# A change to a kernel

A Trainium2 kernel in Tile for eight cores. Each change is traced through the code before it is run; then its result is given, and at the end why.

## The inputs

From the reference program:

~~~python
D_MODEL = 1024
BATCH = 1
SEQ = 1024
DEPTH = 2
HEAD_DIM = 64
ROPE_THETA = 10000.0
EPS = 1e-6
N_MIXERS = 2
DIL_GROUPS = ((128, 1), (512, 4), (2048, 16))
N_DIL_GROUPS = len(DIL_GROUPS)
DIL_HEADS = D_MODEL // HEAD_DIM
DIL_WIDTH = DIL_HEADS * HEAD_DIM
DIL_IN = 3 * N_DIL_GROUPS * DIL_WIDTH + DIL_WIDTH
DIFF_HEADS = D_MODEL // HEAD_DIM // 2
DIFF_QK_DIM = HEAD_DIM
DIFF_V_DIM = 2 * HEAD_DIM
DIFF_WIDTH = DIFF_HEADS * DIFF_V_DIM
DIFF_QK_WIDTH = 2 * DIFF_HEADS * DIFF_QK_DIM
DIFF_IN = 2 * DIFF_QK_WIDTH + 2 * DIFF_WIDTH
Q_BLOCK = 128
N_DIL_LAYERS = (DEPTH + 1) // 2
N_DIFF_LAYERS = DEPTH // 2
kernel_name = "hybrid_dilated_diff_attention_trunk"
_drawn_inputs = setup_float32
def setup_float32(seed: int = 0) -> dict:
    key = jax.random.key(0)
    ks = jax.random.split(key, 12)
    f32 = jnp.float32
    x = jax.random.normal(ks[0], (BATCH, SEQ, D_MODEL), f32)
    norm_pre = 1.0 + 0.05 * jax.random.normal(ks[1], (DEPTH, D_MODEL), f32)
    norm_post = 1.0 + 0.05 * jax.random.normal(ks[2], (DEPTH, D_MODEL), f32)
    dil_w_in = jax.random.normal(ks[3], (N_DIL_LAYERS, D_MODEL, DIL_IN), f32) * D_MODEL ** -0.5
    dil_w_out = jax.random.normal(ks[4], (N_DIL_LAYERS, DIL_WIDTH, D_MODEL), f32) * DIL_WIDTH ** -0.5
    diff_w_in = jax.random.normal(ks[5], (N_DIFF_LAYERS, D_MODEL, DIFF_IN), f32) * D_MODEL ** -0.5
    diff_w_out = jax.random.normal(ks[6], (N_DIFF_LAYERS, DIFF_WIDTH, D_MODEL), f32) * DIFF_WIDTH ** -0.5
    diff_lambda_q1 = 0.1 * jax.random.normal(ks[7], (N_DIFF_LAYERS, DIFF_QK_DIM), f32)
    diff_lambda_k1 = 0.1 * jax.random.normal(ks[8], (N_DIFF_LAYERS, DIFF_QK_DIM), f32)
    diff_lambda_q2 = 0.1 * jax.random.normal(ks[9], (N_DIFF_LAYERS, DIFF_QK_DIM), f32)
    diff_lambda_k2 = 0.1 * jax.random.normal(ks[10], (N_DIFF_LAYERS, DIFF_QK_DIM), f32)
    diff_subln = 1.0 + 0.05 * jax.random.normal(ks[11], (N_DIFF_LAYERS, DIFF_V_DIM), f32)
    return {"x": x, "norm_pre": norm_pre, "norm_post": norm_post,
            "dil_w_in": dil_w_in, "dil_w_out": dil_w_out,
            "diff_w_in": diff_w_in, "diff_w_out": diff_w_out,
            "diff_lambda_q1": diff_lambda_q1, "diff_lambda_k1": diff_lambda_k1,
            "diff_lambda_q2": diff_lambda_q2, "diff_lambda_k2": diff_lambda_k2,
            "diff_subln": diff_subln}
def setup_float32(seed=0):
    import zlib
    import numpy as np
    out = dict(_drawn_inputs(seed))
    spreads = {}
    factors = {'diff_lambda_q2': 23.962,
     'diff_lambda_k2': 46.168,
     'diff_lambda_q1': 8.0,
     'diff_lambda_k1': 8.0}
    for name, (base, spread) in spreads.items():
        noise = np.random.default_rng([zlib.crc32(name.encode()), seed]).standard_normal(out[name].shape)
        drawn = base * np.exp(spread * noise) if base else spread * noise
        out[name] = __import__('jax').numpy.asarray(drawn.astype(out[name].dtype))
    for name, factor in factors.items():
        out[name] = (out[name] * factor).astype(out[name].dtype)
    return out
def setup_inputs():
    return {k: jnp.asarray(v).astype(jnp.bfloat16) for k, v in setup_float32(0).items()}
~~~

## The kernel

This version passes the check below.

~~~python
import heapq
import math
import numpy as np
import ml_dtypes
import concourse.bass as bass
from concourse import mybir
BF = mybir.dt.bfloat16
F32 = mybir.dt.float32
AF = mybir.ActivationFunctionType
ALU = mybir.AluOpType
EPS = 1e-6
GROUPS = [list(range(8))]
LAMBDA_INIT = 0.8 - 0.6 * math.exp(-0.3)
SCALE = 0.125
SQ_MAX = 1.845e19
MS_MAX = 3.4028235e38 / 256.0
def input_shard_spec():
    return {}
def _tables():
    f = 10000.0 ** (-np.arange(0, 64, 2, dtype=np.float32) / 64.0)
    pos = np.arange(1024, dtype=np.float32)
    ang = (f[:, None] * pos[None, :]).astype(np.float32)
    p = np.arange(128)
    cos = np.cos(ang)[p % 32]
    sin = np.sin(ang)[p % 32] * np.where((p % 64) < 32, -1.0, 1.0)[:, None]
    rope = np.stack([cos, sin], 1)
    own = np.zeros((8, 128, 2, 128), np.float32)
    for c in range(8):
        tok = np.concatenate([256 * q + 32 * c + np.arange(32) for q in range(4)])
        own[c] = rope[:, :, tok]
    k = p[:, None]
    q = p[None, :]
    m = np.zeros((128, 4, 128), np.float32)
    m[:, 0] = k <= q
    m[:, 1] = k >= q
    m[:, 2] = (k % 4 == q % 4) & (k // 4 <= q // 4)
    m[:, 3] = k % 4 == q % 4
    ident = np.eye(128, dtype=np.float32)
    swap = np.zeros((128, 128), np.float32)
    swap[p, p ^ 32] = 1.0
    fold = ((k % 32) == (q % 32)).astype(np.float32)
    sel = np.zeros((4, 128), np.float32)
    sel[p // 32, p] = 1.0
    hl = np.zeros((8, 4, 128), np.float32)
    for b in range(4):
        hl[b, b] = hl[4 + b, b] = 1.0
    return rope, own, m, ident, swap, fold, sel, hl
class Net:
    def __init__(self, tc, ins, out):
        self.tc, self.nc, self.ins, self.out = tc, tc.nc, ins, out
        self.now, self.queue, self.seq, self.busy, self.done = 0.0, [], 0, False, set()
    def defer(self, delay, fn, *args):
        self.seq += 1
        heapq.heappush(self.queue, (self.now + delay, self.seq, fn, args))
    def pop(self):
        due, _, fn, args = heapq.heappop(self.queue)
        self.now = max(self.now, due)
        self.busy = True
        fn(*args)
        self.busy = False
    def tick(self, us):
        self.now += us
        if not self.busy:
            while self.queue and self.queue[0][0] <= self.now:
                self.pop()
    def need(self, key):
        assert not self.busy
        while key not in self.done:
            self.pop()
    def flush(self):
        while self.queue:
            self.pop()
    def rstd(self, src_ap, n, tag):
        nc, sm = self.nc, self.small
        v = sm.tile([128, n], F32, tag="rs_v" + tag, bufs=2, name="rs_v")
        self.rstd_ins = nc.vector.tensor_scalar_add(v[:], src_ap, EPS)
        r = sm.tile([128, n], F32, tag="rs_r" + tag, bufs=2, name="rs_r")
        nc.gpsimd.tensor_tensor(r[:], v[:], self.mhalf[:, 0:n], op=ALU.pow)
        return r
    def pt_tile(self, shape, name):
        return self.big.tile(shape, BF, tag="pT", bufs=12, name=name)
    def slot(self, name):
        return self.big.tile([128, 1024], BF, tag="U", bufs=42, name=name)
    def pj(self):
        return self.ps.tile([128, 512], F32, tag="pj", bufs=6, name="pj")
    def pjb(self, shape):
        return self.ps.tile(shape, BF, tag="pj", bufs=6, name="pjb")
    def prologue(self):
        nc, tc, ins = self.nc, self.tc, self.ins
        rope, own, m, ident, swap, fold, sel, hl = _tables()
        b16 = ml_dtypes.bfloat16
        con, big = self.con, self.big
        t = lambda a, n: nc.inline_tensor(np.ascontiguousarray(a), name=n)
        d_rope = t(rope.reshape(128, 2048).astype(b16), "c_rope")
        d_own = t(own.reshape(1024, 256).astype(b16), "c_own")
        d_mask = t(m.reshape(128, 512).astype(b16), "c_mask")
        d_idsw = t(np.concatenate([ident, swap], 1).astype(b16), "c_idsw")
        d_fold = t(fold.astype(np.float32), "c_fold")
        d_sel = t(sel.astype(b16), "c_sel")
        d_hl = t(hl.reshape(8, 512).astype(b16), "c_hl")
        self.x = [None] * 8
        xv = ins["x"][0].rearrange("(t p) d -> p t d", p=128)
        def load_x(tt):
            self.x[tt] = self.slot("x%d" % tt)
            nc.sync.dma_start(self.x[tt][:], xv[:, tt, :])
        load_x(0)
        self.idsw = con.tile([128, 256], BF, name="idsw")
        self.ident, self.swap = self.idsw[:, 0:128], self.idsw[:, 128:256]
        nc.sync.dma_start(self.idsw[:], d_idsw[:])
        load_x(1)
        rows = con.tile([8, 128], BF, name="rows")
        self.hl = con.tile([8, 4, 128], BF, name="hl")
        nc.sync.dma_start(rows[0:8, :], ins["norm_pre"][0].rearrange("(k p) -> k p", p=128))
        pid = nc.sync.partition_id()
        self.w0 = {}
        wv = ins["dil_w_in"][0].rearrange("(k p) c -> p k c", p=128)
        colbase = {"gate": 9216}
        for g in range(3):
            colbase["q%d" % g] = 1024 * g
            colbase["k%d" % g] = 3072 + 1024 * g
            colbase["v%d" % g] = 6144 + 1024 * g
        def load_w0(name):
            w = self.slot("w0" + name)[:].rearrange("p (k c) -> p k c", k=8)
            self.w0[name] = w
            nc.sync.dma_start(w, wv[:, :, bass.ds(pid * 128 + colbase[name], 128)])
        load_x(2)
        load_x(3)
        load_w0("v0")
        nc.sync.dma_start(self.hl[:], d_hl[:].rearrange("k (b e) -> k b e", b=4))
        load_w0("k0")
        self.rope = con.tile([128, 2, 1024], BF, name="rope")
        nc.sync.dma_start(self.rope[:, :, 0:512], d_rope[:].rearrange("p (a t) -> p a t", a=2)[:, :, 0:512])
        load_w0("q0")
        self.mask = con.tile([128, 4, 128], BF, name="mask")
        nc.sync.dma_start(self.mask[:], d_mask[:].rearrange("p (a t) -> p a t", a=4))
        for n in ("v1", "k1", "q1", "v2"):
            load_w0(n)
        load_x(4)
        load_x(5)
        load_w0("k2")
        load_x(6)
        load_w0("q2")
        load_x(7)
        load_w0("gate")
        nc.sync.dma_start(self.rope[:, :, 512:1024], d_rope[:].rearrange("p (a t) -> p a t", a=2)[:, :, 512:1024])
        row1 = con.tile([1, 128], BF, name="row1")
        nc.sync.dma_start(row1[:], ins["diff_subln"][0:1, :])
        self.row1 = row1
        self.own = con.tile([128, 2, 128], BF, name="own")
        nc.sync.dma_start(self.own[:], d_own[bass.ds(pid * 128, 128), :].rearrange("p (a t) -> p a t", a=2))
        self.xr = con.tile([128, 4, 256], BF, name="xr")
        xo = ins["x"][0].rearrange("(q c t) (j e) -> c j t q e", q=4, c=8, t=32, j=4)
        for j in range(4):
            nc.sync.dma_start(self.xr[32 * j:32 * j + 32], xo[bass.ds(pid, 1), j, :, :, :].rearrange("o t q e -> (o t) q e"))
        brow = con.tile([4, 3, 256], BF, name="brow")
        for i, v in enumerate((ins["norm_post"][0], ins["norm_pre"][1], ins["norm_post"][1])):
            nc.sync.dma_start(brow[:, i, :], v.rearrange("(j e) -> j e", j=4))
        sel_t = con.tile([4, 128], BF, name="sel")
        nc.sync.dma_start(sel_t[:], d_sel[:])
        self.fold = con.tile([128, 128], F32, name="fold")
        nc.sync.dma_start(self.fold[:], d_fold[:])
        lrow = con.tile([1, 4, 64], BF, name="lrow")
        for i, n in enumerate(("diff_lambda_q1", "diff_lambda_k1", "diff_lambda_q2", "diff_lambda_k2")):
            nc.sync.dma_start(lrow[:, i, :], ins[n][0:1, :])
        wov = ins["dil_w_out"][0].rearrange("(k p) c -> p k c", p=128)
        self.wo0 = []
        for r in range(8):
            self.wo0.append(self.slot("wo0_%d" % r))
            nc.sync.dma_start(self.wo0[r][:], wov[:, r, :])
        self.ones = con.tile([1, 128], BF, name="ones")
        nc.vector.memset(self.ones[:], 1.0)
        self.mhalf = con.tile([128, 4], F32, name="mhalf")
        nc.gpsimd.memset(self.mhalf[:], -0.5)
        self.one = con.tile([1, 1], F32, name="one")
        nc.vector.memset(self.one[:], 1.0)
        self.ones64 = con.tile([128, 64], BF, name="ones64")
        nc.vector.memset(self.ones64[:], 1.0)
        pt = self.pjb([128, 8])
        nc.tensor.transpose(pt[:], rows[:], self.ident[0:8, 0:8])
        g0 = con.tile([128, 8], BF, name="g0")
        nc.vector.tensor_copy(g0[:], pt[:])
        self.g0 = self.pt_tile([128, 8, 128], "g0x")
        nc.gpsimd.tensor_copy(self.g0[:], g0[:].unsqueeze(2).to_broadcast([128, 8, 128]))
        self.brow, self.sel_t, self.lrow = brow, sel_t, lrow
    def load_l1(self, part):
        nc, ins, big = self.nc, self.ins, self.big
        w1v = ins["diff_w_in"][0].rearrange("(k p) c -> p k c", p=128)
        wo1v = ins["diff_w_out"][0].rearrange("(k p) c -> p k c", p=128)
        for n in part:
            src, base = (wo1v, 0) if n == "o" else (w1v, {"k": 1024, "q": 0, "v": 2048, "g": 3072}[n])
            self.w1[n] = []
            if n in "go":
                half = big.tile([128, 4, 1024], BF, tag="T", bufs=2, name="w1t" + n)
                nc.sync.dma_start(half[:, 0:2, :], src[:, 0:2, base:base + 1024])
                nc.sync.dma_start(half[:, 2:4, :], src[:, 2:4, base:base + 1024])
                self.w1[n] = [half[:, k, :] for k in range(4)]
            for k in range(len(self.w1[n]), 8):
                w = self.slot("w1%s%d" % (n, k))
                nc.sync.dma_start(w[:], src[:, k, base:base + 1024])
                self.w1[n].append(w[:])
    def late_consts(self):
        nc, con = self.nc, self.con
        self.gb = con.tile([128, 3, 256], BF, name="gb")
        for i, w in ((0, 2), (2, 1)):
            p = self.pj()
            nc.tensor.matmul(p[:, 0:256 * w], self.sel_t[:], self.brow[:, i:i + w, :].rearrange("p a e -> p (a e)"), start=True, stop=True)
            nc.scalar.copy(self.gb[:, i:i + w, :].rearrange("p a e -> p (a e)"), p[:, 0:256 * w])
        p = self.pj()
        nc.tensor.matmul(p[:, 0:256], self.ones[:], self.lrow[:].rearrange("p a e -> p (a e)"), start=True, stop=True)
        lv = self.work.tile([128, 4, 64], F32, tag="f2", bufs=2, name="lv")
        nc.vector.tensor_copy(lv[:].rearrange("p a e -> p (a e)"), p[:, 0:256])
        ls = con.tile([128, 2], F32, name="ls")
        lj = self.work.tile([128, 64], F32, tag="ot", bufs=3, name="lj")
        for i in range(2):
            nc.vector.scalar_tensor_tensor(lj[:], lv[:, 2 * i, :], 1.0, lv[:, 2 * i + 1, :], op0=ALU.mult, op1=ALU.mult, accum_out=ls[:, i:i + 1])
        pt = self.pjb([128, 1])
        nc.tensor.transpose(pt[:], self.row1[:], self.ident[0:1, 0:1])
        self.sub = con.tile([128, 1], F32, name="sub")
        nc.vector.tensor_scalar_mul(self.sub[:], pt[:], 0.5 * 0.5 ** 0.5 * (1.0 - LAMBDA_INIT))
        le = con.tile([128, 2], F32, name="le")
        nc.scalar.activation(le[:], ls[:], AF.Exp)
        self.nlam = con.tile([128, 1], F32, name="nlam")
        nc.vector.scalar_tensor_tensor(self.nlam[:], le[:, 1:2], -LAMBDA_INIT, le[:, 0:1], op0=ALU.add, op1=ALU.subtract)
    def norm_x(self, tt):
        nc = self.nc
        h, b = tt // 4, tt % 4
        x = self.x[tt][:]
        junk = self.work.tile([128, 1024], BF, tag="junkx", bufs=1, name="junk")
        ms = self.msx[h][:, b:b + 1]
        nc.scalar.activation(junk[:], x, AF.Square, scale=1.0 / 32.0, accum_out=ms)
    def norm_r(self, h):
        nc, sm = self.nc, self.small
        r = self.rt[h]
        v = sm.tile([128, 4], F32, tag="rxv", bufs=2, name="rxv")
        nc.vector.tensor_scalar_add(v[:], self.msx[h][:], EPS)
        nc.gpsimd.tensor_tensor(r[:, 0:4], v[:], self.mhalf[:, 0:4], op=ALU.pow)
        hl = sm.tile([128, 8], BF, tag="rhl", bufs=2, name="rhl")
        nc.vector.tensor_copy(hl[:, 0:4], r[:, 0:4])
        nc.vector.tensor_tensor(hl[:, 4:8], r[:, 0:4], hl[:, 0:4], op=ALU.subtract)
        def bcast():
            pt = self.pjb([8, 128])
            nc.tensor.transpose(pt[:], hl[:], self.ident)
            rT = sm.tile([8, 128], BF, tag="rT", bufs=2, name="rT")
            nc.vector.tensor_copy(rT[:], pt[:])
            self.tick(0.1)
            self.defer(0.8, spread, rT)
        def spread(rT):
            p = self.pj()
            for b in range(4):
                nc.tensor.matmul(p[:, 128 * b:128 * b + 128], self.hl[:, b, :], rT[:], start=True, stop=True)
            t = self.rope[:, :, 512 * h:512 * h + 512]
            with self.tc.high_priority():
                nc.vector.tensor_tensor(t, t, p[:].unsqueeze(1).to_broadcast([128, 2, 512]), op=ALU.mult)
            self.done.add("spread%d" % h)
            rb = self.rb[h] = self.work.tile([128, 512], F32, tag="rb", bufs=1, name="rb")
            nc.scalar.copy(rb[:], p[:])
            self.tick(0.3)
            self.defer(1.4, perm, rb)
        def perm(rb):
            pp = self.pj()
            for b in range(4):
                nc.tensor.matmul(pp[:, b:b + 1], rb[0:1, :].rearrange("p (i r) -> p r i", r=4)[:, b, :], self.one[:], start=True, stop=True)
            nc.vector.tensor_copy(r[:, 4:8], pp[:, 0:4])
            self.done.add("perm%d" % h)
            self.tick(0.2)
        self.defer(1.9 if h == 0 else 3.0, bcast)
    def fold_g0(self, name, eng):
        w = self.w0[name]
        eng.tensor_tensor(w, w, self.g0[:], op=ALU.mult)
    def norm_xt(self, tt):
        nc = self.nc
        h, b = tt // 4, tt % 4
        pt = self.pjb([128, 8, 128])
        for k in range(8):
            nc.tensor.transpose(pt[:, k, :], self.x[tt][:, 128 * k:128 * k + 128], self.ident)
        dst = self.uT[h][:, :, 128 * b:128 * b + 128]
        if tt in (0, 2, 3, 5, 7):
            nc.vector.tensor_copy(dst, pt[:])
        else:
            nc.scalar.copy(dst, pt[:])
        self.tick(0.53)
    def cols(self, g, ap, b):
        if g == 0:
            return ap[:, 128 * b:128 * b + 128]
        return ap.rearrange("p (i r) -> p r i", r=4)[:, b, :]
    def proj_v(self, h, g, pre=None):
        nc = self.nc
        p = self.pj()
        for b in range(4):
            if pre is not None:
                pre(b)
            for k in range(8):
                nc.tensor.matmul(p[:, 128 * b:128 * b + 128], self.cols(g, self.uT[h][:, k, :], b), self.w0["v%d" % g][:, k, :], start=(k == 0), stop=(k == 7))
            if b < 3:
                self.tick(0.48)
        assert g == 0 or "perm%d" % h in self.done
        r = self.rt[h][:, 0:4] if g == 0 else self.rt[h][:, 4:8]
        nc.vector.tensor_tensor(self.v0[h][g][:], p[:].rearrange("p (b e) -> p b e", b=4), r.unsqueeze(2).to_broadcast([128, 4, 128]), op=ALU.mult)
        self.tick(0.48)
    def rope_apply(self, dst, psum, cos, sin, view, after=None):
        nc = self.nc
        sb = self.work.tile([128, 512], BF, tag="rp_sb", bufs=2, name="rp_sb")
        nc.scalar.copy(sb[:], psum[:])
        t1 = self.work.tile([128, 512], BF, tag="rp_t1", bufs=2, name="rp_t1")
        nc.vector.tensor_tensor(view(t1[:]), view(sb[:]), cos, op=ALU.mult)
        def fin():
            pr = self.pj()
            nc.tensor.matmul(pr[:], self.swap, sb[:], start=True, stop=True)
            t2 = self.work.tile([128, 512], BF, tag="rp_t2", bufs=2, name="rp_t2")
            nc.vector.tensor_tensor(view(t2[:]), view(pr[:]), sin, op=ALU.mult)
            nc.vector.tensor_tensor(dst, t1[:], t2[:], op=ALU.add)
            self.tick(0.22)
            if after is not None:
                after()
        self.defer(1.0, fin)
    def proj_qk(self, h, n, g, after=None):
        nc = self.nc
        p = self.pj()
        for k in range(8):
            nc.tensor.matmul(p[:], self.w0["%s%d" % (n, g)][:, k, :], self.uT[h][:, k, :], start=(k == 0), stop=(k == 7))
            if k % 2 == 1 and k < 7:
                self.tick(0.43)
        assert "spread%d" % h in self.done
        s = slice(512 * h, 512 * h + 512)
        dst = (self.q0 if n == "q" else self.k0)[h][g]
        self.rope_apply(dst, p, self.rope[:, 0, s], self.rope[:, 1, s], lambda a: a, after)
        self.tick(0.43)
    def proj_gate(self, h):
        nc = self.nc
        p = self.pj()
        for k in range(8):
            nc.tensor.matmul(p[:], self.w0["gate"][:, k, :], self.uT[h][:, k, :], start=(k == 0), stop=(k == 7))
            if k % 2 == 1 and k < 7:
                self.tick(0.43)
        t = self.work.tile([128, 512], F32, tag="f2", bufs=2, name="gt0")
        nc.vector.tensor_tensor(t[:], p[:], self.rb[h][:], op=ALU.mult)
        self.sg0[h] = self.silu2(t[:], [128, 512], "sg0")
        self.tick(0.43)
    def silu2(self, p, shape, tag):
        nc = self.nc
        th = self.work.tile([128, 512], BF, tag="th", bufs=2, name="th")
        nc.scalar.activation(th[:], p, AF.Tanh, scale=0.5)
        sg = self.work.tile(shape, BF, tag=tag, bufs=2, name="sg")
        nc.vector.scalar_tensor_tensor(sg[:], th[:], 1.0, p, op0=ALU.add, op1=ALU.mult)
        return sg
    def att0_unit(self, h, g, kind, after=None):
        nc = self.nc
        prev = kind == "prev"
        bs = [b for b in range(4) if not (prev and g == 0 and h == 0 and b == 0)]
        lo = 128 * bs[0]
        sc = [self.pj(), self.pj()]
        def key(b):
            if not prev:
                return h, b
            if g == 0:
                return (h, b - 1) if b else (h - 1, 3)
            return h - 1, b
        for b in bs:
            kh, kb = key(b)
            for hh in range(2):
                r = slice(64 * hh, 64 * hh + 64)
                nc.tensor.matmul(sc[hh][:, 128 * b:128 * b + 128], self.cols(g, self.k0[kh][g][r, :], kb), self.cols(g, self.q0[h][g][r, :], b), start=True, stop=True)
        pT = self.pt_tile([128, 2, 512], "pT")
        for hh in range(2):
            nc.scalar.activation(pT[:, hh, lo:], sc[hh][:, lo:], AF.Exp, scale=SCALE)
        mi = (2 if g == 2 else 0) + (1 if prev else 0)
        for hh in range(2):
            v = pT[:, hh, lo:].rearrange("p (b e) -> p b e", e=128)
            nc.vector.tensor_tensor(v, v, self.mask[:, mi:mi + 1, :].to_broadcast([128, len(bs), 128]), op=ALU.mult)
        first = g == 0 and not prev
        last = g == 2 and (prev or h == 0)
        self.tick(0.55)
        def pv():
            if first:
                self.ov[h] = [self.ps.tile([128, 512], F32, tag="ov", bufs=2, name="ov%d" % i) for i in range(2)]
            num, den = self.ov[h]
            for b in bs:
                kh, kb = key(b)
                for o, lhs in ((num, lambda hh: self.v0[kh][g][:, kb, 64 * hh:64 * hh + 64]), (den, lambda hh: self.ones64[:])):
                    for hh in range(2):
                        nc.tensor.matmul(self.cols(g, o[64 * hh:64 * hh + 64, :], b), lhs(hh), pT[:, hh, 128 * b:128 * b + 128], start=first and b == 0, stop=last and b == 3, tile_position=(0, 64 * hh))
            self.tick(0.55)
            if last:
                self.l0_fin(h)
        self.defer(2.4, pv)
    def l0_att(self, h, g):
        def run():
            self.att0_unit(h, g, "own")
            if g == 0 or h == 1:
                self.defer(1.0, self.att0_unit, h, g, "prev")
        self.defer(1.6, run)
    def l0_fin(self, h):
        with self.tc.high_priority():
            self.l0_fin_(h)
        self.defer(4.7 if h else 14.0, self.mid, h)
    def l0_fin_(self, h):
        nc, tc = self.nc, self.tc
        yt = self.work.tile([128, 512], BF, tag="yt", bufs=1, name="yt")
        den = self.work.tile([128, 512], F32, tag="f2", bufs=2, name="den")
        rc = self.small.tile([128, 16], F32, tag="rc", bufs=2, name="rc")
        rec = self.work.tile([128, 512], F32, tag="f2", bufs=2, name="rec")
        blk = lambda a: a.rearrange("p (c j) -> p c j", j=32)
        num, dn = self.ov[h]
        nc.vector.transpose(den[:], dn[:])
        nc.vector.reciprocal(rc[:], blk(den[:])[:, :, 0])
        nc.vector.transpose(blk(rec[:]), rc[:].unsqueeze(2).to_broadcast([128, 16, 32]))
        nc.vector.scalar_tensor_tensor(yt[:], num[:], 0.5, rec[:], op0=ALU.mult, op1=ALU.mult)
        ys = self.work.tile([128, 8, 64], BF, tag="ys", bufs=1, name="ys")
        tv = lambda a: a.rearrange("w (p s t) -> w p s t", p=2, s=8)
        nc.vector.tensor_tensor(ys[:].rearrange("w s (p t) -> w p s t", p=2), tv(yt[:]), tv(self.sg0[h][:]), op=ALU.mult)
        ya = self.ya[h]
        with tc.collective(replica_groups=GROUPS, shared_outs=[ya[:]], sems=1) as cc:
            inc = cc.remote_dma_broadcast_einops(ya[:], ys[:], remote_sem=cc.sems[0], rearrange="R P S F -> S P R F")
            cc.wait_inc(cc.sems[0], inc, acquire=[ya[:]])
    def mean_sq(self, aps, tag, delay, then, side=None):
        nc, tc = self.nc, self.tc
        n = len(aps)
        ss = self.small.tile([128, n], F32, tag="ss" + tag, bufs=2, name="ss")
        with tc.high_priority():
            for i, a in enumerate(aps):
                junk = self.work.tile([128, 256], BF, tag="junk", bufs=2, name="junkq")
                nc.scalar.activation(junk[:], a, AF.Square, scale=1.0 / 32.0, accum_out=ss[:, i:i + 1])
        def fin():
            with tc.high_priority():
                pf = self.pj()
                nc.tensor.matmul(pf[:, 0:n], self.fold[:], ss[:], start=True, stop=True)
                r = self.rstd(pf[:, 0:n], n, tag)
                if side is not None:
                    with tc.issue_after(self.rstd_ins.ins):
                        side()
                self.tick(0.15)
                then(r)
        self.defer(delay, fin)
    def outproj(self, lhs, wo, po, width):
        nc = self.nc
        for r in range(8):
            for j in range(4):
                nc.tensor.matmul(po[32 * j:32 * j + 32, :], lhs(r), wo[r][:, 256 * j:256 * j + 256], start=(r == 0), stop=(r == 7), tile_position=(0, 32 * j))
    def mid(self, h):
        nc, tc = self.nc, self.tc
        po = self.pj()
        for q in range(2):
            self.outproj(lambda r: self.ya[h][:, r, 32 * q:32 * q + 32], self.wo0, po[:, 256 * q:256 * q + 256], 256)
            self.tick(1.1)
        h1 = self.h1[h]
        g3 = lambda i: self.gb[:, i:i + 1, :].to_broadcast([128, 2, 256])
        u = self.work.tile([128, 2, 256], BF, tag="u1", bufs=1, name="u1")
        pt = {}
        def post(r):
            for q in range(2):
                nc.vector.scalar_tensor_tensor(h1[:, q, :], pg[:, q, :], r[:, q:q + 1], self.xr[:, 2 * h + q, :], op0=ALU.mult, op1=ALU.add)
            hg = self.work.tile([128, 2, 256], F32, tag="f2", bufs=2, name="hg")
            self.mean_sq([h1[:, 0, :], h1[:, 1, :]], "m", 2.6, lambda r: pre(r, hg),
                         side=lambda: nc.vector.tensor_tensor(hg[:], h1[:], g3(1), op=ALU.mult))
            self.done.add("fold2_%d" % h)
        def pre(r, hg):
            nc.vector.tensor_scalar_mul(u[:, 0, :], hg[:, 0, :], r[:, 0:1])
            nc.scalar.mul(u[:, 1, :], hg[:, 1, :], r[:, 1:2])
            self.done.add("fold3_%d" % h)
            self.defer(1.6, trans)
        def trans():
            pt = self.pjb([128, 4, 128])
            for q in range(2):
                for c in range(2):
                    nc.tensor.transpose(pt[:, 2 * q + c, :], u[:, q, 128 * c:128 * c + 128], self.ident)
            with tc.high_priority():
                nc.vector.tensor_copy(self.u1T[h][:], pt[:].rearrange("p (q c) (j t) -> p q c j t", q=2, j=4))
            self.tick(0.3)
            self.done.add("u1T%d" % h)
        pg = self.work.tile([128, 2, 256], F32, tag="f2", bufs=2, name="pg")
        self.mean_sq([po[:, 0:256], po[:, 256:512]], "m", 1.2, post,
                     side=lambda: nc.vector.tensor_tensor(pg[:], po[:].rearrange("p (q e) -> p q e", q=2), g3(0), op=ALU.mult))
    def l1_chunk(self, h, n):
        nc = self.nc
        p = self.pj()
        for m in range(8):
            for k in range(8):
                nc.tensor.matmul(p[:, 64 * m:64 * m + 64], self.w1[n][k][:, 128 * m:128 * m + 128], self.u1T[h][:, :, k % 2, k // 2, :], start=(k == 0), stop=(k == 7))
            if m < 7:
                self.tick(0.27)
        return p
    def l1_proj(self, h, order):
        nc = self.nc
        v3 = lambda a: a.rearrange("p (m t) -> p m t", m=8)
        own = lambda i: self.own[:, i:i + 1, 64 * h:64 * h + 64].to_broadcast([128, 8, 64])
        for n in order:
            p = self.l1_chunk(h, n)
            if n == "g":
                continue
            src = self.work.tile([128, 8, 64], BF, tag="src" + n, bufs=1, name="src" + n)
            flat = src[:].rearrange("p m t -> p (m t)")
            if n == "v":
                nc.scalar.copy(flat, p[:])
                self.l1_send(h, n, src)
            else:
                self.rope_apply(flat, p, own(0), own(1), v3, after=lambda n=n, src=src: self.l1_send(h, n, src))
            self.tick(0.27)
    def l1_send(self, h, n, src):
        tc = self.tc
        dst = {"k": self.kT, "q": self.qT, "v": self.vT}[n][h]
        with tc.collective(replica_groups=GROUPS, shared_outs=[dst[:]], sems=1) as cc:
            inc = cc.remote_dma_broadcast_einops(dst[:], src[:], remote_sem=cc.sems[0], rearrange="R P S (q t) -> S P q R t", sizes={"q": 2})
            cc.wait_inc(cc.sems[0], inc, acquire=[dst[:]])
        self.defer(4.0 if n == "v" else 4.6, self.done.add, n + "T%d" % h)
    def l1_gate(self, h):
        p = self.l1_chunk(h, "g")
        self.sg1[h] = self.silu2(p[:], [128, 512], "sg1")
        self.tick(0.27)
    def tile1(self, ap, b):
        return ap.rearrange("d q r t -> d (q r t)")[:, 128 * b:128 * b + 128]
    def l1_vt(self, h):
        nc = self.nc
        pt = self.pjb([128, 4, 128])
        for b in range(4):
            nc.tensor.transpose(pt[:, b, :], self.tile1(self.vT[h], b), self.ident)
        nc.vector.tensor_copy(self.v1[:, 4 * h:4 * h + 4, 0:128], pt[:])
        self.tick(0.3)
    def l1_scores(self, h, kt):
        nc = self.nc
        b0 = max(0, kt - 4 * h)
        kh, kb = kt // 4, kt % 4
        sc = [self.pj(), self.pj()]
        qv = self.qT[h][:].rearrange("d q r t -> d (q r t)")
        lo = 128 * b0
        for s in range(2):
            r = slice(64 * s, 64 * s + 64)
            nc.tensor.matmul(sc[s][:, lo:], self.tile1(self.kT[kh][r], kb), qv[r, lo:], start=True, stop=True)
        pT = self.pt_tile([128, 2, 512], "p1T")
        lo = 128 * b0
        for s in range(2):
            nc.scalar.activation(pT[:, s, lo:], sc[s][:, lo:], AF.Exp, scale=SCALE)
        if kt >= 4 * h:
            v = pT[:, :, lo:lo + 128]
            nc.vector.tensor_tensor(v, v, self.mask[:, 0:1, :].to_broadcast([128, 2, 128]), op=ALU.mult)
        self.p1[h][kt] = pT
        self.tick(0.3)
    def l1_pv(self, h, b, pTs, pc):
        nc = self.nc
        o = self.ps.tile([128, 2, 256], F32, tag="ov", bufs=2, name="oq")
        n = 4 * h + b + 1
        for s in range(2):
            for kt in range(n):
                nc.tensor.matmul(o[:, s, 0:129], pTs[kt][:, s, 128 * b:128 * b + 128], self.v1[:, kt, 0:129], start=(kt == 0), stop=(kt == n - 1))
        self.tick(0.14 * n)
        sm, wk = self.small, self.work
        with self.tc.high_priority(None if h else 0):
            r = sm.tile([128, 2], F32, tag="r1", bufs=3, name="r1")
            nc.vector.reciprocal(r[:], o[:, :, 128:129].rearrange("p s e -> p (s e)"))
            rl = sm.tile([128, 1], F32, tag="rl", bufs=3, name="rl")
            nc.vector.tensor_tensor(rl[:], r[:, 1:2], self.nlam[:], op=ALU.mult)
            t = wk.tile([128, 128], F32, tag="ot", bufs=3, name="ot")
            nc.scalar.mul(t[:], o[:, 0, 0:128], r[:, 0:1])
            od = wk.tile([128, 128], F32, tag="od", bufs=3, name="od")
            nc.vector.scalar_tensor_tensor(od[:], o[:, 1, 0:128], rl[:], t[:], op0=ALU.mult, op1=ALU.add)
            nc.vector.tensor_scalar(od[:], od[:], SQ_MAX, -SQ_MAX, op0=ALU.min, op1=ALU.max)
            ms = sm.tile([128, 1], F32, tag="oms", bufs=3, name="oms")
            junk = wk.tile([128, 128], BF, tag="junk", bufs=2, name="junko")
            nc.scalar.activation(junk[:], od[:], AF.Square, scale=1.0 / 16.0, accum_out=ms[:])
        self.defer(1.6, self.l1_nrm, h, pc, od, ms)
    def l1_nrm(self, h, pc, od, ms):
        nc, sm, wk = self.nc, self.small, self.work
        with self.tc.high_priority(None if h else 0):
            r0 = sm.tile([128, 1], F32, tag="or0", bufs=3, name="or0")
            v = sm.tile([128, 1], F32, tag="orv", bufs=3, name="orv")
            nc.vector.tensor_scalar_add(v[:], ms[:], 0.5 * EPS)
            nc.gpsimd.tensor_tensor(r0[:], v[:], self.mhalf[:, 0:1], op=ALU.pow)
            lt = sm.tile([128, 1], F32, tag="olt", bufs=3, name="olt")
            nc.vector.tensor_scalar(lt[:], ms[:], MS_MAX, None, op0=ALU.is_lt)
            ob = wk.tile([128, 128], BF, tag="ob", bufs=3, name="ob")
            nc.vector.tensor_scalar(ob[:], od[:], r0[:], lt[:], op0=ALU.mult, op1=ALU.mult)
        self.obs[pc].append(ob)
        if len(self.obs[pc]) == 2:
            self.defer(1.1, self.exchange, h, pc)
    def piece(self, h, b):
        self.l1_pv(h, b, self.p1[h], 2 * h + b // 2)
    def exchange(self, h, pc):
        nc, tc = self.nc, self.tc
        with tc.high_priority(None if h else 0):
            pt = self.pjb([128, 2, 128])
            for i in range(2):
                nc.tensor.transpose(pt[:, i, :], self.obs[pc][i][:], self.ident)
            ysrc = self.work.tile([128, 8, 32], BF, tag="ys1", bufs=2, name="ys1")
            nc.vector.tensor_scalar_mul(ysrc[:].rearrange("p s t -> p (s t)"), pt[:].rearrange("p a e -> p (a e)"), self.sub[:])
            y3 = self.y3[pc]
            with tc.collective(replica_groups=GROUPS, shared_outs=[y3[:]], sems=1) as cc:
                inc = cc.remote_dma_broadcast_einops(y3[:], ysrc[:], remote_sem=cc.sems[0], rearrange="R P S F -> S P R F")
                cc.wait_inc(cc.sems[0], inc, acquire=[y3[:]])
        self.tick(0.15)
        if h == 1:
            self.defer(2.4, self.piece_out, h, pc % 2)
        else:
            self.done.add("y3%d" % pc)
    def piece_out(self, h, q):
        nc, tc = self.nc, self.tc
        pc = 2 * h + q
        yg = self.work.tile([128, 8, 32], BF, tag="yg", bufs=2, name="yg")
        nc.vector.tensor_tensor(yg[:], self.y3[pc][:], self.sg1[h][:].rearrange("p (m t) -> p m t", m=8)[:, :, 32 * q:32 * q + 32], op=ALU.mult)
        po = self.pj()
        self.outproj(lambda r: yg[:, r, :], self.w1["o"], po[:, 0:256], 256)
        self.tick(0.9)
        f = self.work.tile([128, 256], F32, tag="fin", bufs=1, name="fin")
        def fin(r):
            fo = self.work.tile([128, 256], BF, tag="fo", bufs=2, name="fo")
            nc.vector.scalar_tensor_tensor(fo[:], f[:], r[:], self.h1[h][:, q, :], op0=ALU.mult, op1=ALU.add)
            gt = self.big.tile([128, 8, 256], BF, tag="gt", bufs=2, name="gt")[:]
            with tc.collective(replica_groups=GROUPS, shared_outs=[gt], sems=1) as cc:
                inc = cc.remote_dma_broadcast_einops(gt, fo[:], remote_sem=cc.sems[0], repeat="R P F -> S P R F")
                cc.wait_inc(cc.sems[0], inc, acquire=[gt])
            ov = self.out[0].rearrange("(q r t) (j e) -> q j t r e", q=4, r=8, j=4)
            for j in range(4):
                nc.sync.dma_start(ov[pc, j], gt[32 * j:32 * j + 32])
        self.mean_sq([po[:, 0:256]], "p", 0.8, fin, side=lambda: nc.vector.tensor_tensor(f[:], po[:, 0:256], self.gb[:, 2, :], op=ALU.mult))
    def run(self):
        tc, nc = self.tc, self.nc
        with tc.sbuf_pool(name="con", bufs=1) as con, tc.sbuf_pool(name="big", bufs=1) as big, \
                tc.sbuf_pool(name="work", bufs=2) as work, tc.sbuf_pool(name="small", bufs=4) as small, \
                tc.psum_pool(name="ps", bufs=1) as ps:
            self.con, self.big, self.work, self.small, self.ps = con, big, work, small, ps
            self.prologue()
            H = range(2)
            self.uT = [big.tile([128, 8, 512], BF, tag="T", bufs=2, name="uT%d" % h) for h in H]
            self.w1, self.rb = {}, [None, None]
            self.msx = [con.tile([128, 4], F32, name="msx%d" % h) for h in H]
            self.rt = [con.tile([128, 8], F32, name="rt%d" % h) for h in H]
            self.qk0 = [[self.pt_tile([128, 2, 512], "qk%d_%d" % (h, g)) for g in range(3)] for h in H]
            self.k0 = [[t[:, 0, :] for t in r] for r in self.qk0]
            self.q0 = [[t[:, 1, :] for t in r] for r in self.qk0]
            self.v0 = [[con.tile([128, 4, 128], BF, name="v%d_%d" % (h, g)) for g in range(3)] for h in H]
            self.ya = [big.tile([128, 8, 64], BF, name="ya%d" % h) for h in H]
            self.h1 = [big.tile([128, 2, 256], F32, name="h1%d" % h) for h in H]
            self.u1T = [big.tile([128, 2, 2, 4, 32], BF, name="u1T%d" % h) for h in H]
            self.kT = [big.tile([128, 2, 8, 32], BF, name="kT%d" % h) for h in H]
            self.qT = [big.tile([128, 2, 8, 32], BF, name="qT%d" % h) for h in H]
            self.vT = [big.tile([128, 2, 8, 32], BF, name="vT%d" % h) for h in H]
            self.v1 = big.tile([128, 8, 130], BF, name="v1")
            self.y3 = [big.tile([128, 8, 32], BF, name="y3%d" % i) for i in range(4)]
            self.obs = [[] for _ in range(4)]
            self.sg1, self.sg0, self.ov, self.p1 = [None, None], [None, None], [None, None], [{}, {}]
            nc.vector.memset(self.v1[:, :, 128:130], 1.0)
            with tc.manual_schedule(engines={mybir.EngineType.PE, mybir.EngineType.Pool}):
                self.program()
    def program(self):
        nc = self.nc
        for tt in range(4):
            self.norm_x(tt)
            self.norm_xt(tt)
            if tt == 1:
                self.fold_g0("v0", nc.vector)
        self.fold_g0("k0", nc.vector)
        self.fold_g0("q0", nc.vector)
        self.norm_r(0)
        for n in ("v1", "k1", "q1", "v2", "k2", "q2", "gate"):
            self.fold_g0(n, nc.gpsimd if n in ("q1", "k2", "gate") else nc.vector)
        for h in range(2):
            for g in range(3):
                self.proj_v(h, g)
                self.proj_qk(h, "k", g)
                self.proj_qk(h, "q", g, after=lambda h=h, g=g: self.l0_att(h, g))
                if h == 0 and g > 0:
                    for tt in (2 * g + 2, 2 * g + 3):
                        self.norm_x(tt)
                        self.defer(3.0 + (tt % 2), self.norm_xt, tt)
                    if g == 2:
                        self.norm_r(1)
            self.proj_gate(h)
            if h == 0:
                self.late_consts()
                self.load_l1("kqvgo")
        self.need("u1T0")
        self.l1_proj(0, "vkq")
        self.need("fold2_1")
        self.l1_gate(0)
        self.need("fold3_1")
        self.l1_scores(0, 0)
        self.l1_vt(0)
        self.l1_scores(0, 1)
        self.need("u1T1")
        self.l1_proj(1, "q")
        self.l1_scores(0, 2)
        self.l1_proj(1, "k")
        self.l1_scores(0, 3)
        for b in range(4):
            self.piece(0, b)
        self.l1_proj(1, "v")
        for kt in range(8):
            self.defer(0.9 * kt if kt < 5 else 1.8 + 0.55 * kt, self.l1_scores, 1, kt)
        self.defer(3.0, self.l1_vt, 1)
        for b, t in enumerate((5.6, 6.2, 7.0, 7.6)):
            self.defer(t, self.piece, 1, b)
        self.defer(0.5, self.piece_out, 0, 0)
        self.defer(1.6, self.piece_out, 0, 1)
        self.l1_gate(1)
        self.flush()
def kernel(tc, ins, outs):
    Net(tc, ins, outs[0]).run()
~~~

## The check

Each version is built for the chip and then run in the instruction-level simulator with its race detector on. The run must end, and the outputs must be finite and agree with the reference within bounds. A version can fail by a data race, a semaphore race, a deadlock, NaN or inf, wrong values, a read of memory that it has not written, or a refusal by the build. The simulator fills memory that was never written with NaN and refuses most reads of bytes that still belong to an earlier tile. Tile gives a tile its slot at its first write; tiles of one tag take their slots in the order in which the code first writes them, while other ready work may be reordered; a deadlock over slots is found when the kernel is built. The race detector takes semaphore waits and drains, with what follows from them, as order. Queue order serves between TensorE's matmuls and transposes, except in the row-tile case below; on another engine it does not order a compute instruction's write after an earlier compute instruction's read, whatever the distance. It also counts as data races, when nothing orders them, two engines on one PSUM bank and 32-partition quadrant, reads included; two matmuls from different row tiles of one tiling mode into one bank and quadrant; and two Pool instructions in which different Q7 cores both read or both write the same 16 partitions, the cores being counted from each operand's start partition. A wait on an engine's compute instruction covers its earlier compute instructions. Most reads of SBUF or PSUM bytes last written under another tensor's name are refused, padding included.

## Change 1, to the kernel above

~~~diff
--- before.py
+++ after.py
@@ -637,7 +637,7 @@
             self.obs = [[] for _ in range(4)]
             self.sg1, self.sg0, self.ov, self.p1 = [None, None], [None, None], [None, None], [{}, {}]
             nc.vector.memset(self.v1[:, :, 128:130], 1.0)
-            with tc.manual_schedule(engines={mybir.EngineType.PE, mybir.EngineType.Pool}):
+            with tc.manual_schedule(engines={mybir.EngineType.PE, mybir.EngineType.Pool, mybir.EngineType.DVE, mybir.EngineType.Activation}):
                 self.program()
     def program(self):
         nc = self.nc
~~~

### Trace

1. One hunk, in `run`: the `engines` set of `tc.manual_schedule` grows from PE and Pool to PE, Pool, DVE and Activation. No tile shape, tag, `bufs` count, bank, semaphore, index or operand changes. What alters is the issue order of VectorE and ScalarE instructions traced under `self.program()`: they now issue in the order the code emits them, as PE and Pool already did. `self.prologue()` and the `v1` memset stay outside the block.

2. Question: can fixed order break a data dependency? Reads and writes of the same tile are tracked from trace order, so each producer is already earlier in the trace than its consumer. `issue_after(self.rstd_ins.ins)` adds an edge to an instruction already traced. No cycle comes from plain data edges. Operands stay legal, since none changed.

3. What remains is slot edges. A tile's first write waits until the slot's former tile has had all its accesses. If such an access is traced later on the same in-order engine than the new first write, the engine waits on itself. Places to count are `f2` and tags whose tiles live across a `defer`, among them `rb`, `od`, `oms`, `ob`, `rp_*`.

4. `f2`, `bufs=2`. In `mid`, `pg` is written by the first `side()` and read by `post` before `hg` is written. `hg` then lives 2.6 until `pre`. In `l0_fin_`, `den` is read by `nc.vector.reciprocal` before `rec` is first written, so `hg`, then `den`, then `rec` in `den`'s slot fit into two. `f` (`fin`, `bufs=1`) is written and read inside one callback. No cycle among these pairings.

5. `rb`, `bufs=1`. `spread(1)` comes at least 3.0 + 0.8 after `norm_r(1)`, while `proj_gate(0)` reads `rb[0]` after three ticks of 0.43, though popped callbacks can stretch those. This is not settled here exactly; the next tag can be computed.

6. `od`, `bufs=3`. `l1_pv` writes `od`, then `self.defer(1.6, self.l1_nrm, h, pc, od, ms)`; the last read of `od` is in `l1_nrm`: `nc.vector.tensor_scalar(ob[:], od[:], r0[:], lt[:], ...)`. The loop `for b in range(4): self.piece(0, b)` makes four tiles. Does `l1_nrm` for b=0 get traced before the fourth write?

7. Take clock 0 at the loop's start. `l1_proj(1, "k")` deferred its rope `fin` by 1.0, followed by ticks of 0.27 and 0.3 (`l1_scores(0, 3)`), so `fin` is due at 0.43. The `q` one ran during the `k` chunk's seven ticks. `need("u1T1")` has already seen `mid(1)` through, and the attention callbacks precede it. Remaining entries are `done.add`, which do not tick.
b=0: n=1, tick 0.14, clock 0.14; `od0` written; `l1_nrm` due 1.74.
b=1: n=2, tick 0.28, clock 0.42; `fin` not due; `od1` written; due 2.02.
b=2: n=3, tick 0.42, clock 0.84; `fin` pops and its own `tick(0.22)` gives 1.06; `od2` written; due 2.66.
b=3: n=4, tick 0.56, clock 1.62, below 1.74. Nothing pops; `od3` is written.

8. So the DVE trace holds `od3 = scalar_tensor_tensor` before the `ob` instruction that reads `od0`. Three slots hold `od0`, `od1`, `od2`, none with its `l1_nrm` traced. `od3` needs the slot of `od0`, which is released only after that `ob`. Both are VectorE instructions, now in fixed order: a cycle.

9. Before the change the scheduler could issue the `l1_nrm` VectorE work of b=0 ahead of `od3`. That work needs only `ms` from ScalarE and `pow` on Pool; Pool order does not place it behind `od3`, and PE's fourth group does not depend on `od3`. That explains why three buffers sufficed.

10. `oms`, also `bufs=3`, repeats the pattern: the fourth `ms` is first written by an in-order ScalarE Square of `od3`, itself stuck, and waits on b=0's VectorE reads traced later. It is a second symptom of the same overlap. `r1`, `rl` and `ot` are consumed inside `l1_pv`, so they close.

11. Ranking: the `od` cycle follows from the trace order and is independent of run timing. Slots are assigned while building, so it should be met there, before any race could show. No new unordered access was found. The forecast is a slot deadlock on tag `od` at piece 3 of half 0, unless an earlier tag such as `rb` stops it in the same manner.

Verdict before the run: it deadlocks (chance of passing: 4 in 100).

### Result

The version deadlocked.

~~~text
concourse.bass_interp.DeadlockException: Deadlock detected!
Tile od_2046 (needed by I-2047, InstTensorScalarPtr from kernel.py::554) is waiting for a slot of tag 'od' (without tag= or offset=, a tile's tag is its name) of pool 'work' (bufs=3); all of that tag's slots are held by od_1980, od_1997, od_2025.
If the tiles on a line above must be live at the same time, raise bufs= for their tag or give some of them another tag.
Core 0, ins I-2048, InstTensorScalarPtr from kernel.py::555 deadlocked waiting for instruction I-2047, InstTensorScalarPtr from kernel.py::554 to complete in instruction I-2048
Core 0, ins I-2051, InstActivation from kernel.py::558 deadlocked waiting for instruction I-2048, InstTensorScalarPtr from kernel.py::555 to complete in instruction I-2051
Core 0, ins I-2063, InstTensorScalarPtr from kernel.py::565 deadlocked waiting for instruction I-2048, InstTensorScalarPtr from kernel.py::555 to start in instruction I-2063
Core 0, ins I-2064, InstTensorTensor from kernel.py::566 deadlocked waiting for instruction I-2063, InstTensorScalarPtr from kernel.py::565 to complete in instruction I-2064
Core 0, ins I-2066, InstTensorScalarPtr from kernel.py::568 deadlocked waiting for instruction I-2063, InstTensorScalarPtr from kernel.py::565 to start in instruction I-2066
Core 0, ins I-2068, InstTensorScalarPtr from kernel.py::570 deadlocked waiting for instruction I-2064, InstTensorTensor from kernel.py::566 to complete in instruction I-2068
Core 0, ins I-2068, InstTensorScalarPtr from kernel.py::570 deadlocked waiting for instruction I-2066, InstTensorScalarPtr from kernel.py::568 to complete in instruction I-2068
Core 0, ins I-2079, InstTensorScalarPtr from kernel.py::565 deadlocked waiting for instruction I-2068, InstTensorScalarPtr from kernel.py::570 to start in instruction I-2079
Core 0, ins I-2079, InstTensorScalarPtr from kernel.py::565 deadlocked waiting for instruction I-2063, InstTensorScalarPtr from kernel.py::565 to start in instruction I-2079
[cut]
~~~

## Trying a fix

Steps 7 and 8 hold: `od_2046`, needed by I-2047 for piece 3, finds `bufs=3` filled by `od_1980`, `od_1997` and `od_2025`. Step 10 names `oms` likewise. Both tags need a fourth slot; the same count serves half 1, where four pieces also precede the first `l1_nrm`.

~~~diff
--- before.py
+++ after.py
@@ -551,8 +551,8 @@
             t = wk.tile([128, 128], F32, tag="ot", bufs=3, name="ot")
             nc.scalar.mul(t[:], o[:, 0, 0:128], r[:, 0:1])
-            od = wk.tile([128, 128], F32, tag="od", bufs=3, name="od")
+            od = wk.tile([128, 128], F32, tag="od", bufs=4, name="od")
             nc.vector.scalar_tensor_tensor(od[:], o[:, 1, 0:128], rl[:], t[:], op0=ALU.mult, op1=ALU.add)
             nc.vector.tensor_scalar(od[:], od[:], SQ_MAX, -SQ_MAX, op0=ALU.min, op1=ALU.max)
-            ms = sm.tile([128, 1], F32, tag="oms", bufs=3, name="oms")
+            ms = sm.tile([128, 1], F32, tag="oms", bufs=4, name="oms")
             junk = wk.tile([128, 128], BF, tag="junk", bufs=2, name="junko")
             nc.scalar.activation(junk[:], od[:], AF.Square, scale=1.0 / 16.0, accum_out=ms[:])
~~~

Each half writes only four `od` and four `oms` tiles, and half 0's reads are traced before half 1's writes. `ob` keeps three: its fourth write waits for transposes that need nothing later on VectorE. The cost is 512 plus about 32 bytes per partition on an estimated total near 211,900 of about 212,800, which is tight. A hidden later slot cycle is the other risk; none was found by counting. Chance of passing: 80 in 100.

The patched version passed the check.

The run confirms that four slots end the slot cycle and that nothing it hid fails the check; the patched version was not run on a chip. The patch cures the fault and keeps all four engines, for a little SBUF. "Both tags need a fourth slot" is false of `oms`: the VectorE reads that free its first tile do not wait for the fourth Square. The `oms` hunk was not run alone, so neither hunk is proven by itself.

## Why change 1 failed

The rule comes from the changed line and the slot rule: an engine named in `manual_schedule` issues in traced order, so a tile's first write must not wait for a slot whose last use is traced later on that engine. Before the change VectorE was outside the set, and the scheduler could issue the ready `l1_nrm` work ahead of the fourth `od`. That protected these lines.

On a chip. The build stops while the instructions are being ordered, so no program exists and nothing reaches a chip.

The trace in hindsight. The forecast was right, by the right cause. Steps 7 and 8 decided it. Recounted, `fin` is due at 1.0 − 0.27 − 0.3 = 0.43, just after 0.42, and the fourth tile comes at 1.62, ahead of 1.74.

Step 10 goes wrong in "repeats the pattern". The fourth Square is on ScalarE, while the readers that free the first `ms` are on VectorE and do not wait for that Square. Three `oms` slots alone would make ScalarE wait, with no cycle shown; this was not run. The patched version has four.

Step 4 goes wrong in "`hg` then lives 2.6 until `pre`". The tile is made in `post`, but its first write is the `side()` inside the deferred `fin` that then calls `pre`, so `hg` takes its slot only there. The step's conclusion of no cycle is not harmed.

Step 5 left `rb` open. The message names `od`, and the patched version passes with `rb` at `bufs=1`, which settles that doubt.

To carry over. When an engine is added to `manual_schedule`, count for each tag how many tiles are first written in traced order before the deferred last read of the oldest one on that same engine, and compare the count with `bufs`. If the release is on another engine, follow whether that engine really waits back before calling it a cycle.
